# A change to a kernel

A Trainium2 kernel in Tile. Each change is traced through the code before it is run; then its result is given, and at the end why.

## The inputs

From the reference program:

~~~python
D_MODEL = 1024
BATCH = 1
SEQ = 2048
DEPTH = 1
N_META = 16
D_MIX = D_MODEL
D_CONV = D_MIX // 2
CONV_HEADS = 8
CONV_WIDTH = 3
D_RET = D_MIX - D_CONV
RET_HEADS = 4
RET_HEAD_DIM = D_RET // RET_HEADS
CHUNK = 128
ROPE_BASE = 10000.0
EPS = 1e-6
N_PROJ = 8
kernel_name = "hymba_conv_retention_hybrid"
_drawn_inputs = setup_inputs
def setup_inputs(seed: int = 0) -> dict:
    key = jax.random.key(seed)
    ks = jax.random.split(key, 8)
    x = jax.random.normal(ks[0], (BATCH, SEQ, D_MODEL), jnp.float32)
    meta = jax.random.normal(ks[1], (N_META, D_MODEL), jnp.float32)
    norm1_g = 1.0 + 0.02 * jax.random.normal(ks[2], (D_MODEL,), jnp.float32)
    w_in = jax.random.normal(ks[3], (D_MODEL, N_PROJ * D_CONV), jnp.float32) * D_MODEL ** -0.5
    conv_w = jax.random.normal(ks[4], (CONV_WIDTH, D_CONV), jnp.float32) * CONV_WIDTH ** -0.5
    ret_norm_g = 1.0 + 0.02 * jax.random.normal(ks[5], (D_RET,), jnp.float32)
    w_out = jax.random.normal(ks[6], (D_MIX, D_MODEL), jnp.float32) * D_MIX ** -0.5
    final_g = 1.0 + 0.02 * jax.random.normal(ks[7], (D_MODEL,), jnp.float32)
    return {"x": x, "meta": meta, "norm1_g": norm1_g, "w_in": w_in, "conv_w": conv_w,
            "ret_norm_g": ret_norm_g, "w_out": w_out, "final_g": final_g}
def setup_inputs(seed=0):
    import zlib
    import numpy as np
    out = dict(_drawn_inputs(seed))
    spreads = {}
    factors = {'norm1_g': 2.678, 'ret_norm_g': 7.685, 'final_g': 2.863}
    for name, (base, spread) in spreads.items():
        noise = np.random.default_rng([zlib.crc32(name.encode()), seed]).standard_normal(out[name].shape)
        drawn = base * np.exp(spread * noise) if base else spread * noise
        out[name] = __import__('jax').numpy.asarray(drawn.astype(out[name].dtype))
    for name, factor in factors.items():
        out[name] = (out[name] * factor).astype(out[name].dtype)
    return out
~~~

## The kernel

This version passes the check below. Lines that stand in the diff are not repeated here, as marked.

~~~python
from contextlib import ExitStack
import concourse.bass as bass
import concourse.tile as tile
from concourse import mybir
from concourse._compat import with_exitstack
from concourse.masks import make_identity
F32 = mybir.dt.float32
F32R = mybir.dt.float32r
BF16 = mybir.dt.bfloat16
# ... lines 10 to 27 stand in the diff
    freqs = (1.0 / (10000.0 ** (np.arange(half) / half))).astype(np.float32)
    pos = np.arange(NMETA + SEQ, dtype=np.float32)
    ang = (freqs[:, None] * pos[None, :]).astype(np.float64)
    cos, sin = np.cos(ang), np.sin(ang)
    rot = np.stack([np.concatenate([cos, cos], 0), np.concatenate([sin, -sin], 0)], 1)
    lg = np.log(np.float32(1.0) - np.float32(2.0) ** (-5.0 - np.arange(NG, dtype=np.float32)))
    lg = lg.astype(np.float32).astype(np.float64)
    i = np.arange(P, dtype=np.float64)
    causal = (i[None, :] >= i[:, None]).astype(np.float64)
    mask = np.stack([causal * np.exp(-(P + i[:, None] + 1) * g) for g in lg], 1)
    kd = np.stack([np.exp(-(i + 1) * g) for g in lg], 1)
    kd_meta = np.zeros((P, NG))
    kd_meta[:NMETA] = kd[P - NMETA :]
    row = np.stack([np.exp((P + i + 1) * g) * P**-0.5 for g in lg], 1)
    cols = np.concatenate([kd, kd_meta, row, row * row], 1)
    chunk_decay = [float(np.exp(P * g)) for g in lg]
    return {
        "rot": rot.astype(np.float32),
        "mask": mask.astype(np.float32),
        "cols": cols.astype(np.float32),
    }, chunk_decay
@with_exitstack
def hybrid_trunk(ctx: ExitStack, tc: tile.TileContext, t, out: bass.AP, chunk_decay):
    nc = tc.nc
    x = t["x"]
# ... lines 53 to 80 stand in the diff
        nc.vector.tensor_scalar(
# ... lines 82 to 114 stand in the diff
            in1=col.rearrange("p (a c) -> p a c", c=1).broadcast_to([n, a, n]),
            op=ALU.mult,
        )
        rp = ps_misc()
        nc.tensor.matmul(
# ... lines 120 to 397 stand in the diff
    from concourse.bass_utils import run_bass_kernel_spmd
# ... lines 399 to 420 stand in the diff
    nc = bacc.Bacc("TRN2", target_bir_lowering=False, num_devices=1)
    ins, aps = {}, {}
    for name, a in arrays.items():
        a = np.ascontiguousarray(a)
        ins[f"in_{name}"] = a
        aps[name] = nc.dram_tensor(f"in_{name}", a.shape, mybir.dt.from_np(a.dtype), kind="ExternalInput").ap()
    out = nc.dram_tensor("out_y", (SEQ, D), F32, kind="ExternalOutput").ap()
    with tile.TileContext(nc, schedule_with_timeline_sim=True) as tc:
        hybrid_trunk(tc, aps, out, chunk_decay)
    r = run_bass_kernel_spmd(nc, [ins], core_ids=[0])
    return r.results[0]["out_y"].reshape(1, SEQ, D)
~~~

## The check

Each version is built for the chip and then run in the instruction-level simulator with its race detector on. The run must end, and the outputs must be finite and agree with the reference within bounds. A version can fail by a data race, a semaphore race, a deadlock, NaN or inf, wrong values, a read of memory that it has not written, or a refusal by the build. The simulator fills memory that was never written with NaN and refuses most reads of bytes that still belong to an earlier tile. Tile gives a tile its slot at its first write; tiles of one tag take their slots in the order in which the code first writes them, while other ready work may be reordered; a deadlock over slots is found when the kernel is built.

## Change 1, to the kernel above

~~~diff
--- before.py
+++ after.py
@@ -10,18 +10,19 @@
 AF = mybir.ActivationFunctionType
 ALU = mybir.AluOpType
 P = 128
-WB, WR, XR = 4, 2, 2
 D = 1024
 SEQ = 2048
 NMETA = 16
 KT = D // P
 NG = 4
 EPS = 1e-6
-BLK = 512
-NR = SEQ // BLK
-CH = BLK // P
-W0 = NMETA + BLK
+HB = 512
+NR = 2
+BLK = SEQ // NR
+CH = HB // P
+KH = KT // 2
 CX, CB, CC, CG, Q, K, V, RG = range(8)
+RING, RAW, SUMS, GEN, COPIES = 4, 6, 2, 16, 2
 def retention_constants():
     import numpy as np
     half = P // 2
@@ -53,28 +54,102 @@
     const = ctx.enter_context(tc.tile_pool(name="const", bufs=1))
     sb = ctx.enter_context(tc.tile_pool(name="sb", bufs=2))
     ps = ctx.enter_context(tc.tile_pool(name="ps", bufs=4, space=bass.MemoryType.PSUM))
+    dram = ctx.enter_context(tc.tile_pool(name="dram", bufs=1, space=bass.MemoryType.DRAM))
     def ps_proj():
-        return ps.tile([P, BLK], F32, name="pj", tag="pj", bufs=4)
+        return ps.tile([P, HB], F32, name="pj", tag="pj", bufs=4)
     def ps_misc():
-        return ps.tile([P, BLK], F32, name="ms", tag="ms", bufs=4)
+        return ps.tile([P, HB], F32, name="ms", tag="ms", bufs=4)
+    def gen(name="g"):
+        return sb.tile([P, 2 + HB], F32, name=name, tag="g", bufs=GEN)
     def split(hi, lo, src):
         nc.scalar.copy(out=hi, in_=src)
         nc.vector.tensor_tensor(out=lo, in0=src, in1=hi.bitcast(F32), op=ALU.subtract)
-    def weight_unit(src, a, pieces=1):
-        raw = sb.tile([P, a, KT * P // a], F32, name="w_raw", tag="w_raw", bufs=WR)
-        hi = sb.tile([P, a, KT * P // a], F32R, name="w_hi", tag="w_hi", bufs=WB)
-        lo = sb.tile([P, a, KT * P // a], F32R, name="w_lo", tag="w_lo", bufs=WB)
-        src = src.rearrange("p (a b) -> p a b", a=a)
-        n = a // pieces
-        for i in range(pieces):
-            s = slice(i * n, (i + 1) * n)
-            nc.sync.dma_start(raw[:, s], src[:, s])
-            split(hi[:, s], lo[:, s], raw[:, s])
-        return hi, lo
-    def square_sum(src, ss):
-        junk = sb.tile([P, D], BF16, name="junk", tag="junk", bufs=1)
-        n = src.shape[0]
-        nc.scalar.activation(junk[:n], src, AF.Square, accum_out=ss)
+    def add(eng, out, a, b):
+        eng.tensor_tensor(out=out, in0=a, in1=b, op=ALU.add)
+    def sub(eng, out, a, b):
+        eng.tensor_tensor(out=out, in0=a, in1=b, op=ALU.subtract)
+    def stationary(loads):
+        raw = []
+        for load in loads:
+            a = sb.tile([P, HB], F32, name="ra", tag="ra", bufs=RAW)
+            load(a)
+            raw.append(a)
+        a11, a12, a21, a22 = raw
+        def parts(src):
+            hi = sb.tile([P, HB], F32R, name="wh", tag="wh", bufs=RING)
+            lo = sb.tile([P, HB], F32R, name="wl", tag="wl", bufs=RING)
+            split(hi, lo, src)
+            return hi, lo
+        def total(op, a, b):
+            s = sb.tile([P, HB], F32, name="sa", tag="sa", bufs=SUMS)
+            op(nc.gpsimd, s, a, b)
+            return s
+        w = [parts(a11), parts(a12)]
+        s1 = total(add, a21, a22)
+        s2 = total(sub, s1, a11)
+        w += [parts(s2), parts(s1)]
+        w.append(parts(total(sub, a11, a21)))
+        w.append(parts(total(sub, a12, s2)))
+        w.append(parts(a22))
+        return w, raw
+    def moving(blocks):
+        m = [[] for _ in range(7)]
+        for kt in range(KH):
+            b11, b12, b21, b22 = blocks(kt)
+            def parts(i, src):
+                hi = sb.tile([P, HB], F32R, name=f"mh{i}{kt}", tag=f"mh{i}{kt}", bufs=1)
+                lo = sb.tile([P, HB], F32R, name=f"ml{i}{kt}", tag=f"ml{i}{kt}", bufs=1)
+                split(hi, lo, src)
+                m[i].append((hi, lo))
+            def total(eng, a, b):
+                s = sb.tile([P, HB], F32, name="sa", tag="sa", bufs=SUMS)
+                sub(eng, s, a, b)
+                return s
+            parts(0, b11)
+            parts(1, b21)
+            t1 = total(nc.gpsimd, b12, b11)
+            t2 = total(nc.vector, b22, t1)
+            parts(2, t2)
+            parts(3, t1)
+            parts(4, total(nc.gpsimd, b22, b12))
+            parts(5, b22)
+            parts(6, total(nc.vector, b21, t2))
+        return m
+    def quad(loads, m, take, extra=None):
+        w, raw = stationary(loads)
+        if extra:
+            extra(raw)
+        def product(i, bank, first):
+            (wh, wl) = w[i]
+            for kt in range(KH):
+                ks = slice(kt * P, (kt + 1) * P)
+                mh, ml = m[i][kt]
+                for n, (a, b) in enumerate(((wl, mh), (wh, ml), (wh, mh))):
+                    nc.tensor.matmul(
+                        bank, a[:, ks], b, start=first and kt == 0 and n == 0, stop=kt == KH - 1 and n == 2,
+                        skip_group_check=not first,
+                    )
+        def copy(bank):
+            c = sb.tile([P, HB], F32, name="tc", tag="tc", bufs=COPIES)
+            nc.scalar.copy(out=c, in_=bank)
+            return c
+        xb = ps_proj()
+        product(0, xb, True)
+        c = copy(xb)
+        yb = ps_proj()
+        product(1, yb, True)
+        take(0, 0, yb, c)
+        product(2, xb, False)
+        u2 = copy(xb)
+        zb = ps_proj()
+        product(3, zb, True)
+        c = copy(zb)
+        product(4, xb, False)
+        take(1, 1, xb, c)
+        product(5, zb, False)
+        take(0, 1, zb, u2)
+        product(6, xb, False)
+        take(1, 0, xb, None)
     def rsqrt_mean(r, total):
         n, w = total.shape
         v = sb.tile([P, CH], F32, name="rs_v", tag="rs_v", bufs=4)
@@ -82,33 +157,9 @@
             out=v[:n, :w], in0=total, scalar1=1.0 / D, scalar2=EPS, op0=ALU.mult, op1=ALU.add
         )
         nc.gpsimd.tensor_tensor(out=r, in0=v[:n, :w], in1=neg_half[:n, :w], op=ALU.pow)
-    gain = const.tile([P, KT], F32, name="gain")
-    nc.scalar.dma_start(gain, t["norm1_g"])
-    def load_raw(r):
-        src = t["xT0"] if r == 0 else t["xT"][r - 1]
-        w = W0 if r == 0 else BLK
-        rows = []
-        for k in range(0, KT, 2):
-            xr = sb.tile([P, 2, W0], F32, name="xr", tag="xr", bufs=XR)
-            for j in range(2) if r == 0 else [slice(0, 2)]:
-                eng = nc.scalar if r == 0 else nc.sync
-                eng.dma_start(xr[:, j, :w], src[:, k : k + 2, :][:, j, :])
-            rows += [xr[:, 0, :w], xr[:, 1, :w]]
-        return rows
-    def split_x(r, xr):
-        w = W0 if r == 0 else BLK
-        xh = sb.tile([P, KT, W0], F32R, name="xh", tag="xh", bufs=1)
-        xl = sb.tile([P, KT, W0], F32R, name="xl", tag="xl", bufs=1)
-        for k in range(KT):
-            nc.scalar.mul(xh[:, k, :w], xr[k], gain[:, k : k + 1])
-            nc.vector.scalar_tensor_tensor(
-                out=xl[:, k, :w], in0=xr[k], scalar=gain[:, k : k + 1], in1=xh[:, k, :w].bitcast(F32),
-                op0=ALU.mult, op1=ALU.subtract,
-            )
-        return xh, xl
     def spread(col, n, dst):
         a = col.shape[1]
-        diag = sb.tile([P, CH, P], F32, name="diag", tag="y")
+        diag = sb.tile([P, HB], F32, name="rot", tag="rot", bufs=1).rearrange("p (a c) -> p a c", a=CH)
         nc.vector.tensor_tensor(
             out=diag[:n, :a, :n],
             in0=ident[:n, :n].rearrange("p (a c) -> p a c", a=1).broadcast_to([n, a, n]),
@@ -120,278 +171,358 @@
             rp[:, : a * n].rearrange("p (a c) -> p a c", a=a), ones[:n, :], diag[:n, :a, :n], start=True, stop=True
         )
         nc.scalar.copy(out=dst, in_=rp[:, : a * n])
-    def row_factors(r):
-        nm = NMETA if r == 0 else 0
-        w = nm + BLK
-        rr = sb.tile([P, W0], F32, name="rr", tag="rr", bufs=1)
-        rr2 = sb.tile([P, W0], F32, name="rr2", tag="rr2", bufs=1)
-        ys = []
-        if nm:
-            mt = sb.tile([P, D], F32, name="yo", tag="yo", bufs=CH)
-            nc.sync.dma_start(mt[:nm], t["meta"])
-            ss = sb.tile([P, CH], F32, name="ss", tag="ss", bufs=4)
-            square_sum(mt[:nm], ss[:nm, 0:1])
-            rc = sb.tile([P, CH], F32, name="rc", tag="rc")
-            rsqrt_mean(rc[:nm, 0:1], ss[:nm, 0:1])
-            spread(rc[:nm, 0:1], nm, rr[:, :nm])
-        ss = sb.tile([P, CH], F32, name="ss", tag="ss", bufs=4)
-        for c in range(CH):
-            y = sb.tile([P, D], F32, name="yo", tag="yo", bufs=CH)
-            row = r * BLK + c * P
-            nc.sync.dma_start(y, x[row : row + P, :])
-            square_sum(y, ss[:, c : c + 1])
-            ys.append(y)
-        rc = sb.tile([P, CH], F32, name="rc", tag="rc")
-        rsqrt_mean(rc, ss)
-        spread(rc, P, rr[:, nm:w])
-        nc.gpsimd.tensor_tensor(out=rr2[:, :w], in0=rr[:, :w], in1=rr[:, :w], op=ALU.mult)
-        rot_k = sb.tile([P, 2, W0], F32, name="rot_k", tag="rot_k", bufs=1)
-        rot_q = sb.tile([P, 2, W0], F32, name="rot_q", tag="rot_q", bufs=1)
-        p0 = NMETA + r * BLK - nm
-        nc.sync.dma_start(rot_k[:, :, :w], t["rot"][:, :, p0 : p0 + w])
-        for a in range(2):
-            nc.gpsimd.tensor_tensor(out=rot_q[:, a, :w], in0=rot_k[:, a, :w], in1=rr[:, :w], op=ALU.mult)
-            nc.gpsimd.tensor_tensor(out=rot_k[:, a, :w], in0=rot_q[:, a, :w], in1=rr[:, :w], op=ALU.mult)
-        return ys, rr, rr2, rot_k, rot_q
-    def project(section, g, xh, xl, blocks):
-        wh, wl = weight_unit(t["w_in"][section * NG + g], KT)
-        for off, n in blocks:
-            pj = ps_proj()
-            for i, (wt, xt) in enumerate(((wl, xh), (wh, xl), (wh, xh))):
-                for k in range(KT):
-                    nc.tensor.matmul(
-                        pj[:, :n], wt[:, k, :], xt[:, k, off : off + n],
-                        start=i == 0 and k == 0, stop=i == 2 and k == KT - 1,
-                    )
-            yield pj[:, :n], off, n
-    def row_products(acc, lhs_h, lhs_l, units, order, pieces=1):
-        first = True
-        for u in order:
-            wh, wl = weight_unit(units[u], 2, pieces)
-            for pj, off, n in acc:
-                for k in range(2):
-                    kt = 2 * u + k
-                    for i, (lt, wt) in enumerate(((lhs_l, wh), (lhs_h, wl), (lhs_h, wh))):
-                        nc.tensor.matmul(
-                            pj, lt[:, kt, off : off + n], wt[:, k, :],
-                            start=first and k == 0 and i == 0, stop=u == order[-1] and k == 1 and i == 2,
-                        )
-            first = False
-    def values(r, nm, xh, xl):
-        acc = [(ps_proj(), nm + c * P, P) for c in range(CH)]
-        if nm:
-            acc.append((ps_misc()[:nm], 0, nm))
-        row_products(acc, xh, xl, t["w_v"], range(KT // 2), 2 if r == 0 else 1)
-        v = sb.tile([P, CH, BLK], F32, name="v", tag="v", bufs=1)
-        for c in range(CH):
-            nc.scalar.copy(out=v[:, c, :], in_=acc[c][0])
-        vm = None
-        if nm:
-            vm = sb.tile([P, BLK], F32, name="vm", tag="vm", bufs=1)
-            nc.scalar.copy(out=vm[:nm], in_=acc[CH][0])
-        return v, vm
-    conv_carry = [None] * NG
-    state = [None] * NG
-    def conv_group(g, r, nm, xh, xl, rr, rr2, mh, ml):
-        with_meta = [(0, 272), (272, 256)] if nm else [(0, BLK)]
-        plain = [(nm, BLK)]
-        rows = slice(nm, nm + BLK)
-        u = sb.tile([P, 2 + W0], F32, name="u", tag="u")
-        if r == 0:
-            nc.gpsimd.memset(u[:, 0:2], 0.0)
-        else:
-            nc.gpsimd.tensor_copy(out=u[:, 0:2], in_=conv_carry[g])
-        for pj, off, n in project(CC, g, xh, xl, with_meta):
-            nc.vector.tensor_tensor(out=u[:, 2 + off : 2 + off + n], in0=pj, in1=rr2[:, off : off + n], op=ALU.mult)
-        for pj, off, n in project(CX, g, xh, xl, with_meta):
-            s = u[:, 2 + off : 2 + off + n]
-            nc.vector.tensor_tensor(out=s, in0=pj, in1=s, op=ALU.mult)
-        if r < NR - 1:
-            conv_carry[g] = sb.tile([P, 2], F32, name=f"carry{g}", tag=f"carry{g}")
-            nc.gpsimd.tensor_copy(out=conv_carry[g], in_=u[:, nm + BLK : nm + BLK + 2])
-        c = sb.tile([P, BLK], F32, name="mix", tag="mix")
-        nc.scalar.mul(c, u[:, 2 + nm : 2 + nm + BLK], conv_w[:, g, 2:3])
-        for tap in (1, 0):
-            nc.vector.scalar_tensor_tensor(
-                out=c, in0=u[:, tap + nm : tap + nm + BLK], scalar=conv_w[:, g, tap : tap + 1], in1=c,
-                op0=ALU.mult, op1=ALU.add,
-            )
-        sg = sb.tile([P, BLK], F32, name="gate", tag="gate")
-        for pj, _, _ in project(CG, g, xh, xl, plain):
-            nc.vector.tensor_tensor(out=sg, in0=pj, in1=rr[:, rows], op=ALU.mult)
-        nc.scalar.activation(sg, sg, AF.Silu)
-        nc.gpsimd.tensor_tensor(out=sg, in0=sg, in1=rr[:, rows], op=ALU.mult)
-        for pj, _, _ in project(CB, g, xh, xl, plain):
-            nc.vector.tensor_tensor(out=c, in0=pj, in1=c, op=ALU.mult)
-        nc.vector.tensor_tensor(out=c, in0=c, in1=sg, op=ALU.mult)
-        split(mh[:, g, :], ml[:, g, :], c)
-    def rotary(pj, off, n, dst, table):
-        h = P // 2
-        s = slice(off, off + n)
-        rot = sb.tile([P, BLK], F32, name="rot", tag="rot", bufs=1)
-        nc.vector.tensor_tensor(out=dst, in0=pj, in1=table[:, 0, s], op=ALU.mult)
-        nc.vector.tensor_tensor(out=rot[:h, :n], in0=pj[h:], in1=table[h:, 1, s], op=ALU.mult)
-        nc.vector.tensor_tensor(out=rot[h:, :n], in0=pj[:h], in1=table[:h, 1, s], op=ALU.mult)
-        nc.vector.tensor_tensor(out=dst, in0=dst, in1=rot[:, :n], op=ALU.add)
-    def head(h, r, nm, xh, xl, rr, rot_k, rot_q, v, vm, mh, ml):
-        with_meta = [(0, 272), (272, 256)] if nm else [(0, BLK)]
-        plain = [(nm, BLK)]
-        hs = slice(h * P, (h + 1) * P)
-        kT = sb.tile([P, W0], F32, name="kT", tag="kT")
-        for pj, off, n in project(K, h, xh, xl, with_meta):
-            rotary(pj, off, n, kT[:, off : off + n], rot_k)
-        qT = sb.tile([P, BLK], F32, name="qT", tag="qT")
-        for pj, off, n in project(Q, h, xh, xl, plain):
-            rotary(pj, off, n, qT, rot_q)
-        sg = sb.tile([P, BLK], F32, name="gate", tag="gate")
-        for pj, _, _ in project(RG, h, xh, xl, plain):
-            nc.vector.tensor_tensor(out=sg, in0=pj, in1=rr[:, nm : nm + BLK], op=ALU.mult)
-        nc.scalar.activation(sg, sg, AF.Silu)
-        if nm:
-            tp = ps_misc()
-            nc.tensor.transpose(tp[:nm, :P], kT[:, :nm], ident)
-            km = sb.tile([P, P], F32, name="km", tag="km", bufs=1)
-            nc.scalar.mul(km[:nm], tp[:nm, :P], kdm_col[:nm, h : h + 1])
-            up = ps_misc()
-            nc.tensor.matmul(up[:, :P], km[:nm], vm[:nm, hs], start=True, stop=True)
-            state[h] = sb.tile([P, P], F32, name=f"state{h}", tag=f"state{h}", bufs=2)
-            nc.vector.tensor_copy(out=state[h], in_=up[:, :P])
-        tp = ps_misc()
-        for c in range(CH):
-            nc.tensor.transpose(tp[:, c * P : (c + 1) * P], kT[:, nm + c * P : nm + (c + 1) * P], ident)
-        kd = sb.tile([P, CH, P], F32, name="kd", tag="kd")
-        nc.scalar.mul(kd.rearrange("p c d -> p (c d)"), tp, kd_col[:, h : h + 1])
-        sc = ps_misc().rearrange("p (c i) -> p c i", c=CH)
-        for c in range(CH):
-            nc.tensor.matmul(
-                sc[:, c, :], kT[:, nm + c * P : nm + (c + 1) * P], qT[:, c * P : (c + 1) * P], start=True, stop=True
-            )
-        pm = sb.tile([P, CH, P], F32, name="pm", tag="pm", bufs=1)
-        nc.vector.tensor_tensor(out=pm, in0=sc, in1=mask[:, h : h + 1, :].broadcast_to([P, CH, P]), op=ALU.mult)
-        up = ps_misc().rearrange("p (c d) -> p c d", c=CH)
-        for c in range(CH):
-            nc.tensor.matmul(up[:, c, :], kd[:, c, :], v[:, c, hs], start=True, stop=True)
-        states = [state[h]]
-        for c in range(CH if r < NR - 1 else CH - 1):
-            tag = f"state{h}" if c == CH - 1 else "state"
-            nxt = sb.tile([P, P], F32, name=tag, tag=tag, bufs=2 if c == CH - 1 else 6)
-            nc.vector.scalar_tensor_tensor(
-                out=nxt, in0=states[-1], scalar=chunk_decay[h], in1=up[:, c, :], op0=ALU.mult, op1=ALU.add
-            )
-            states.append(nxt)
-        state[h] = states[-1]
-        o = ps_misc().rearrange("p (c e) -> p c e", c=CH)
-        for c in range(CH):
-            nc.tensor.matmul(o[:, c, :], pm[:, c, :], v[:, c, hs], start=True, stop=False)
-            nc.tensor.matmul(o[:, c, :], qT[:, c * P : (c + 1) * P], states[c], start=False, stop=True)
-        st = sb.tile([P, CH, 6], F32, name="st", tag="st")
-        mv = sb.tile([P, CH, 2], F32, name="mv", tag="mv")
-        for c in range(CH):
-            nc.vector.bn_stats(out=st[:, c, :], in_=o[:, c, :])
-        for c in range(CH):
-            nc.vector.bn_aggr(out=mv[:, c, :], in_=st[:, c, :])
-        rs = sb.tile([P, CH, 1], F32, name="rs", tag="rs")
-        nc.vector.tensor_scalar(
-            out=rs, in0=mv[:, :, 1:2], scalar1=row2_col[:, h : h + 1], scalar2=EPS, op0=ALU.mult, op1=ALU.add
-        )
-        rp = sb.tile([P, CH, 1], F32, name="rp", tag="rp")
-        nc.gpsimd.tensor_tensor(out=rp, in0=rs, in1=neg_half.rearrange("p (c a) -> p c a", a=1), op=ALU.pow)
-        nc.vector.tensor_scalar(
-            out=rs, in0=rp, scalar1=row_col[:, h : h + 1], scalar2=None, op0=ALU.mult
-        )
-        y = sb.tile([P, CH, P], F32, name="y", tag="y")
-        for c in range(CH):
-            nc.vector.tensor_scalar(
-                out=y[:, c, :], in0=o[:, c, :], scalar1=mv[:, c, 0:1], scalar2=rs[:, c, :],
-                op0=ALU.subtract, op1=ALU.mult,
-            )
-        yT = ps_misc()
-        for c in range(CH):
-            nc.tensor.transpose(yT[:, c * P : (c + 1) * P], y[:, c, :], ident)
-        m = sb.tile([P, BLK], F32, name="mix", tag="mix")
-        nc.vector.scalar_tensor_tensor(
-            out=m, in0=yT, scalar=ret_g[:, h : h + 1], in1=sg, op0=ALU.mult, op1=ALU.mult
-        )
-        split(mh[:, NG + h, :], ml[:, NG + h, :], m)
-    def output(r, ys, mh, ml):
-        last = r == NR - 1
-        halves = [slice(i * BLK, (i + 1) * BLK) for i in range(2)]
-        ss = [sb.tile([P, CH], F32, name="ss", tag="ss", bufs=4) for _ in range(CH)]
-        def add(c, half, po):
-            cs = halves[half]
-            nc.vector.tensor_tensor(out=ys[c][:, cs], in0=po, in1=ys[c][:, cs], op=ALU.add)
-            junk = sb.tile([P, D], BF16, name="junk", tag="junk", bufs=1)
-            nc.scalar.activation(junk[:, :BLK], ys[c][:, cs], AF.Square, accum_out=ss[c][:, half : half + 1])
-        def finish(c):
-            tot = sb.tile([P, 1], F32, name="tot", tag="tot")
-            nc.vector.tensor_tensor(out=tot, in0=ss[c][:, 0:1], in1=ss[c][:, 1:2], op=ALU.add)
-            rs = sb.tile([P, 1], F32, name="rf", tag="rf")
-            rsqrt_mean(rs, tot)
-            row = r * BLK + c * P
-            for cs in halves if last else [slice(0, D)]:
-                nc.vector.scalar_tensor_tensor(
-                    out=ys[c][:, cs], in0=ys[c][:, cs], scalar=rs, in1=final_g[:, cs], op0=ALU.mult, op1=ALU.mult
-                )
-                nc.sync.dma_start(out[row : row + P, cs], ys[c][:, cs])
-        order = (2, 3, 0, 1)
-        for half in range(2):
-            units = t["w_out"][half]
-            if not (last and half == 1):
-                acc = [(ps_proj(), c * P, P) for c in range(CH)]
-                row_products(acc, mh, ml, units, order)
-                for c in range(CH):
-                    add(c, half, acc[c][0])
-                    if half == 1:
-                        finish(c)
-                continue
-            ws = {u: weight_unit(units[u], 2) for u in order}
-            for c in range(CH):
-                po = ps_proj()
-                tok = slice(c * P, (c + 1) * P)
-                for u in order:
-                    wh, wl = ws[u]
-                    for k in range(2):
-                        kt = 2 * u + k
-                        for i, (lt, wt) in enumerate(((ml, wh), (mh, wl), (mh, wh))):
-                            nc.tensor.matmul(
-                                po, lt[:, kt, tok], wt[:, k, :],
-                                start=u == order[0] and k == 0 and i == 0, stop=u == order[-1] and k == 1 and i == 2,
-                            )
-                add(c, half, po)
-                finish(c)
-    xs = split_x(0, load_raw(0))
+    gain = const.tile([P, KT], F32, name="gain")
+    nc.scalar.dma_start(gain, t["norm1_g"])
     ident = const.tile([P, P], F32, name="ident")
     make_identity(nc, ident)
     ones = const.tile([P, P], F32, name="ones")
     nc.gpsimd.memset(ones, 1.0)
     neg_half = const.tile([P, CH], F32, name="neg_half")
     nc.gpsimd.memset(neg_half, -0.5)
+    meta_s = const.tile([P, KT, NMETA], F32, name="meta_s")
     cols = const.tile([P, 4 * NG], F32, name="cols")
     conv_w = const.tile([P, NG, 3], F32, name="conv_w")
     ret_g = const.tile([P, NG], F32, name="ret_g")
     mask = const.tile([P, NG, P], F32, name="mask")
-    final_g = const.tile([P, D], F32, name="final_g")
     kd_col, kdm_col, row_col, row2_col = (cols[:, NG * i : NG * (i + 1)] for i in range(4))
+    def raw_slice(src):
+        a = sb.tile([P, HB], F32, name="ra", tag="ra", bufs=RAW)
+        nc.sync.dma_start(a, src)
+        return a
+    def normalise(a, kt, rr):
+        nc.vector.scalar_tensor_tensor(
+            out=a, in0=a, scalar=gain[:, kt : kt + 1], in1=rr, op0=ALU.mult, op1=ALU.mult
+        )
+        return a
+    def factors_first(src):
+        slices, acc = [], None
+        for kt in range(KT):
+            a = gen("x0")[:, :HB]
+            (nc.sync if kt % 2 else nc.scalar).dma_start(a, src(kt))
+            slices.append(a)
+        for kt in range(KT):
+            sq = sb.tile([P, HB], F32, name="tc", tag="tc", bufs=COPIES)
+            nc.scalar.activation(sq, slices[kt], AF.Square)
+            if acc is None:
+                acc = sq
+            else:
+                add(nc.vector, sq, sq, acc)
+                acc = sq
+        ss = ps_misc()
+        for c in range(CH):
+            nc.tensor.matmul(ss[:, c : c + 1], acc[:, c * P : (c + 1) * P], ones[:, 0:1], start=True, stop=True)
+        rc = sb.tile([P, CH], F32, name="rc", tag="rc")
+        rsqrt_mean(rc, ss[:, :CH])
+        return slices, rc
+    def factors(r, j):
+        ss = sb.tile([P, 2, CH], F32, name="ss", tag="ss")
+        for c in range(CH):
+            row = r * BLK + j * HB + c * P
+            for half in range(2):
+                a = gen("xk")[:, :HB]
+                nc.sync.dma_start(a, x[row : row + P, half * HB : (half + 1) * HB])
+                junk = sb.tile([P, HB], BF16, name="junk", tag="junk", bufs=1)
+                nc.scalar.activation(junk, a, AF.Square, accum_out=ss[:, half, c : c + 1])
+        add(nc.vector, ss[:, 0, :], ss[:, 0, :], ss[:, 1, :])
+        rc = sb.tile([P, CH], F32, name="rc", tag="rc")
+        rsqrt_mean(rc, ss[:, 0, :])
+        return rc
+    def row_factors(r):
+        rr = sb.tile([P, BLK], F32, name="rr", tag="rr", bufs=1)
+        for j in range(2):
+            spread(factors(r, j), P, rr[:, j * HB : (j + 1) * HB])
+        return rr
+    def moving_x(r, rr):
+        def blocks(kt):
+            return [
+                normalise(raw_slice(t["xT"][r, j, k]), k, rr[:, j * HB : (j + 1) * HB])
+                for k in (kt, kt + KH)
+                for j in range(2)
+            ]
+        return moving(blocks)
+    def first_moving_x():
+        rr = sb.tile([P, BLK], F32, name="rr", tag="rr", bufs=1)
+        sl = []
+        for j in range(2):
+            s, rc = factors_first(lambda kt: t["xT"][0, j, kt])
+            sl.append(s)
+            spread(rc, P, rr[:, j * HB : (j + 1) * HB])
+        def blocks(kt):
+            return [
+                normalise(sl[j][k], k, rr[:, j * HB : (j + 1) * HB]) for k in (kt, kt + KH) for j in range(2)
+            ]
+        return moving(blocks)
+    def normalise_meta():
+        w = KT * NMETA
+        raw = gen("mt")[:, :w].rearrange("p (k c) -> p k c", k=KT)
+        nc.sync.dma_start(raw, t["metaT"])
+        sq = gen("sq")[:, :w].rearrange("p (k c) -> p k c", k=KT)
+        nc.vector.tensor_tensor(out=sq, in0=raw, in1=raw, op=ALU.mult)
+        ss = ps_misc()
+        for kt in range(KT):
+            nc.tensor.matmul(ss[:NMETA, 0:1], sq[:, kt, :], ones[:, 0:1], start=kt == 0, stop=kt == KT - 1)
+        rc = sb.tile([P, CH], F32, name="rc", tag="rc")
+        rsqrt_mean(rc[:NMETA, 0:1], ss[:NMETA, 0:1])
+        rm = sb.tile([P, NMETA], F32, name="rm", tag="rm", bufs=1)
+        spread(rc[:NMETA, 0:1], NMETA, rm)
+        for kt in range(KT):
+            nc.vector.scalar_tensor_tensor(
+                out=meta_s[:, kt, :], in0=raw[:, kt, :], scalar=gain[:, kt : kt + 1], in1=rm,
+                op0=ALU.mult, op1=ALU.mult,
+            )
+    def meta_products(raw, dst):
+        pm = ps_misc()
+        for i in range(2):
+            for kt in range(KT):
+                w = raw[2 * i + kt // KH]
+                ks = slice(kt % KH * P, (kt % KH + 1) * P)
+                nc.tensor.matmul(
+                    pm[:, i * NMETA : (i + 1) * NMETA], w[:, ks], meta_s[:, kt, :], start=kt == 0, stop=kt == KT - 1
+                )
+        nc.scalar.copy(out=dst.rearrange("p i c -> p (i c)"), in_=pm[:, : 2 * NMETA])
+    def w_loads(n):
+        return [lambda a, i=i: nc.sync.dma_start(a, t["w_in"][n, i]) for i in range(4)]
+    mixed = [
+        dram.tile([2, 2, 2, P, KH, P], F32, name=f"mixed{b}", tag=f"mixed{b}") for b in range(SEQ // HB)
+    ]
+    def store_mixed(r, j, kt, m):
+        d = mixed[2 * r + j]
+        nc.sync.dma_start(
+            d[:, :, kt // KH, :, kt % KH, :].rearrange("a i p c -> p a i c"),
+            m.rearrange("p (a i c) -> p a i c", a=2, i=2),
+        )
+    conv_carry = [None] * NG
+    state = [None] * NG
+    def conv_group(g, r, m):
+        u = [gen("u") for _ in range(2)]
+        mp = sb.tile([P, 2, NMETA], F32, name="mp", tag="mp")
+        held = [None]
+        def take(i, j, pp, c):
+            s = u[j][:, 2:]
+            if c is None:
+                nc.vector.tensor_tensor(out=s, in0=pp, in1=s, op=ALU.mult)
+            elif i == 1:
+                add(nc.vector, c, pp, c)
+                held[0] = c
+            else:
+                add(nc.vector, s, pp, c)
+                if j == 1:
+                    nc.gpsimd.tensor_tensor(out=s, in0=s, in1=held[0], op=ALU.mult)
+        quad(w_loads(2 * (NG + g)), m, take, (lambda raw: meta_products(raw, mp)) if r == 0 else None)
+        if r == 0:
+            nc.gpsimd.tensor_tensor(
+                out=u[0][:, 0:2], in0=mp[:, 0, NMETA - 2 :], in1=mp[:, 1, NMETA - 2 :], op=ALU.mult
+            )
+        else:
+            nc.gpsimd.tensor_copy(out=u[0][:, 0:2], in_=conv_carry[g])
+        nc.gpsimd.tensor_copy(out=u[1][:, 0:2], in_=u[0][:, HB : HB + 2])
+        if r < NR - 1:
+            conv_carry[g] = sb.tile([P, 2], F32, name=f"carry{g}", tag=f"carry{g}", bufs=1)
+            nc.gpsimd.tensor_copy(out=conv_carry[g], in_=u[1][:, HB : HB + 2])
+        cs, sgs = [], [None, None]
+        for j in range(2):
+            c = gen("c")[:, :HB]
+            nc.scalar.mul(c, u[j][:, 2:], conv_w[:, g, 2:3])
+            for tap in (1, 0):
+                nc.vector.scalar_tensor_tensor(
+                    out=c, in0=u[j][:, tap : tap + HB], scalar=conv_w[:, g, tap : tap + 1], in1=c,
+                    op0=ALU.mult, op1=ALU.add,
+                )
+            cs.append(c)
+        def take(i, j, pp, c):
+            if i == 0:
+                sgs[j] = gen("sg")[:, :HB]
+                add(nc.vector, sgs[j], pp, c)
+                nc.scalar.activation(sgs[j], sgs[j], AF.Silu)
+                nc.gpsimd.tensor_tensor(out=cs[j], in0=cs[j], in1=sgs[j], op=ALU.mult)
+                return
+            if c is not None:
+                add(nc.vector, c, pp, c)
+                pp = c
+            nc.vector.tensor_tensor(out=cs[j], in0=pp, in1=cs[j], op=ALU.mult)
+        quad(w_loads(2 * (NG + g) + 1), m, take)
+        for j in range(2):
+            store_mixed(r, j, g, cs[j])
+    def rotary(a, table):
+        h = P // 2
+        w = a.shape[1]
+        rot = sb.tile([P, HB], F32, name="rot", tag="rot", bufs=1)
+        nc.vector.tensor_tensor(out=rot[:h, :w], in0=a[h:], in1=table[h:, 1, :], op=ALU.mult)
+        nc.vector.tensor_tensor(out=rot[h:, :w], in0=a[:h], in1=table[:h, 1, :], op=ALU.mult)
+        nc.vector.tensor_tensor(out=a, in0=a, in1=table[:, 0, :], op=ALU.mult)
+        add(nc.vector, a, a, rot[:, :w])
+    def head(h, r, m, rot_t):
+        k, v = [None, None], [None, None]
+        tables = [rot_t[:, :, NMETA + j * HB : NMETA + (j + 1) * HB] for j in range(2)]
+        mp = sb.tile([P, 2, NMETA], F32, name="mp", tag="mp")
+        def take(i, j, pp, c):
+            d = gen("kv")[:, :HB]
+            if c is None:
+                nc.scalar.copy(out=d, in_=pp)
+            else:
+                add(nc.vector, d, pp, c)
+            if i == 0:
+                rotary(d, tables[j])
+                k[j] = d
+            else:
+                v[j] = d
+        quad(w_loads(2 * h), m, take, (lambda raw: meta_products(raw, mp)) if r == 0 else None)
+        if r == 0:
+            rotary(mp[:, 0, :], rot_t[:, :, :NMETA])
+            tp = ps_misc()
+            nc.tensor.transpose(tp[:NMETA, :P], mp[:, 0, :], ident)
+            nc.tensor.transpose(tp[:NMETA, P : 2 * P], mp[:, 1, :], ident)
+            kvm = sb.tile([P, 2 * P], F32, name="kvm", tag="kvm", bufs=1)
+            nc.scalar.mul(kvm[:NMETA, :P], tp[:NMETA, :P], kdm_col[:NMETA, h : h + 1])
+            nc.scalar.copy(out=kvm[:NMETA, P:], in_=tp[:NMETA, P : 2 * P])
+            up = ps_misc()
+            nc.tensor.matmul(up[:, :P], kvm[:NMETA, :P], kvm[:NMETA, P:], start=True, stop=True)
+            state[h] = sb.tile([P, P], F32, name=f"state{h}", tag=f"state{h}", bufs=1)
+            nc.vector.tensor_copy(out=state[h], in_=up[:, :P])
+        states = [state[h]]
+        vt = []
+        for j in range(2):
+            tp = ps_misc()
+            for c in range(CH):
+                nc.tensor.transpose(tp[:, c * P : (c + 1) * P], k[j][:, c * P : (c + 1) * P], ident)
+            kd = gen("kd")[:, :HB]
+            nc.scalar.mul(kd, tp, kd_col[:, h : h + 1])
+            tp = ps_misc()
+            for c in range(CH):
+                nc.tensor.transpose(tp[:, c * P : (c + 1) * P], v[j][:, c * P : (c + 1) * P], ident)
+            vj = gen("vj")[:, :HB]
+            nc.scalar.copy(out=vj, in_=tp)
+            vt.append(vj)
+            last = r == NR - 1 and j == 1
+            up = ps_misc()
+            for c in range(CH - last):
+                cs = slice(c * P, (c + 1) * P)
+                nc.tensor.matmul(up[:, cs], kd[:, cs], vj[:, cs], start=True, stop=True)
+            for c in range(CH - last):
+                keep = j == 1 and c == CH - 1
+                tag = f"state{h}" if keep else "state"
+                nxt = sb.tile([P, P], F32, name=tag, tag=tag, bufs=1 if keep else 2 * CH)
+                nc.vector.scalar_tensor_tensor(
+                    out=nxt, in0=states[-1], scalar=chunk_decay[h], in1=up[:, c * P : (c + 1) * P],
+                    op0=ALU.mult, op1=ALU.add,
+                )
+                states.append(nxt)
+        q, sg = [None, None], [None, None]
+        def take(i, j, pp, c):
+            d = gen("qg")[:, :HB]
+            if c is not None:
+                add(nc.vector, d, pp, c)
+            if i == 0:
+                rotary(d, tables[j])
+                q[j] = d
+            else:
+                nc.scalar.activation(d, pp if c is None else d, AF.Silu)
+                sg[j] = d
+        quad(w_loads(2 * h + 1), m, take)
+        state[h] = states[-1]
+        for j in range(2):
+            sc = ps_misc()
+            for c in range(CH):
+                cs = slice(c * P, (c + 1) * P)
+                nc.tensor.matmul(sc[:, cs], k[j][:, cs], q[j][:, cs], start=True, stop=True)
+            pm = gen("pm")[:, :HB]
+            nc.vector.tensor_tensor(
+                out=pm.rearrange("p (c i) -> p c i", c=CH), in0=sc.rearrange("p (c i) -> p c i", c=CH),
+                in1=mask[:, h : h + 1, :].broadcast_to([P, CH, P]), op=ALU.mult,
+            )
+            o = ps_misc()
+            for c in range(CH):
+                cs = slice(c * P, (c + 1) * P)
+                nc.tensor.matmul(o[:, cs], pm[:, cs], vt[j][:, cs], start=True, stop=False)
+                nc.tensor.matmul(o[:, cs], q[j][:, cs], states[j * CH + c], start=False, stop=True)
+            st = sb.tile([P, CH, 6], F32, name="st", tag="st")
+            mv = sb.tile([P, CH, 2], F32, name="mv", tag="mv")
+            for c in range(CH):
+                nc.vector.bn_stats(out=st[:, c, :], in_=o[:, c * P : (c + 1) * P])
+            for c in range(CH):
+                nc.vector.bn_aggr(out=mv[:, c, :], in_=st[:, c, :])
+            rs = sb.tile([P, CH, 1], F32, name="rs", tag="rs")
+            nc.vector.tensor_scalar(
+                out=rs, in0=mv[:, :, 1:2], scalar1=row2_col[:, h : h + 1], scalar2=EPS, op0=ALU.mult, op1=ALU.add
+            )
+            rp = sb.tile([P, CH, 1], F32, name="rp", tag="rp")
+            nc.gpsimd.tensor_tensor(out=rp, in0=rs, in1=neg_half.rearrange("p (c a) -> p c a", a=1), op=ALU.pow)
+            nc.vector.tensor_scalar(out=rs, in0=rp, scalar1=row_col[:, h : h + 1], scalar2=None, op0=ALU.mult)
+            y = gen("y")[:, :HB]
+            for c in range(CH):
+                cs = slice(c * P, (c + 1) * P)
+                nc.vector.tensor_scalar(
+                    out=y[:, cs], in0=o[:, cs], scalar1=mv[:, c, 0:1], scalar2=rs[:, c, :],
+                    op0=ALU.subtract, op1=ALU.mult,
+                )
+            yT = ps_misc()
+            for c in range(CH):
+                cs = slice(c * P, (c + 1) * P)
+                nc.tensor.transpose(yT[:, cs], y[:, cs], ident)
+            nc.vector.scalar_tensor_tensor(
+                out=sg[j], in0=yT, scalar=ret_g[:, h : h + 1], in1=sg[j], op0=ALU.mult, op1=ALU.mult
+            )
+            store_mixed(r, j, KH + h, sg[j])
+    def output(pair, m, final_g):
+        d = mixed[pair // 2]
+        loads = [
+            lambda a, i=i, k=k: nc.sync.dma_start(a.rearrange("p (k c) -> p k c", k=KH), d[pair % 2, i, k])
+            for i in range(2)
+            for k in range(2)
+        ]
+        ys = [[None, None], [None, None]]
+        ss = sb.tile([P, 2, 2], F32, name="so", tag="so")
+        for i in range(2):
+            for j in range(2):
+                y = gen("yo")[:, :HB]
+                row = (2 * pair + i) * P
+                nc.sync.dma_start(y, x[row : row + P, j * HB : (j + 1) * HB])
+                ys[i][j] = y
+        def take(i, j, pp, c):
+            y = ys[i][j]
+            if c is not None:
+                add(nc.gpsimd, y, y, c)
+            add(nc.vector, y, pp, y)
+            junk = sb.tile([P, HB], BF16, name="junk", tag="junk", bufs=1)
+            nc.scalar.activation(junk, y, AF.Square, accum_out=ss[:, i, j : j + 1])
+        quad(loads, m, take)
+        for i in range(2):
+            tot = sb.tile([P, 1], F32, name="tot", tag="tot")
+            add(nc.vector, tot, ss[:, i, 0:1], ss[:, i, 1:2])
+            rs = sb.tile([P, 1], F32, name="rf", tag="rf")
+            rsqrt_mean(rs, tot)
+            row = (2 * pair + i) * P
+            for j in range(2):
+                cs = slice(j * HB, (j + 1) * HB)
+                y = ys[i][j]
+                nc.vector.scalar_tensor_tensor(
+                    out=y, in0=y, scalar=rs, in1=final_g[:, cs], op0=ALU.mult, op1=ALU.mult
+                )
+                nc.sync.dma_start(out[row : row + P, cs], y)
+    m = first_moving_x()
+    normalise_meta()
+    nc.sync.dma_start(cols, t["cols"])
+    nc.sync.dma_start(conv_w, t["conv_w"])
+    nc.sync.dma_start(ret_g, t["ret_norm_g"])
+    nc.sync.dma_start(mask, t["mask"])
     for r in range(NR):
-        nm = NMETA if r == 0 else 0
-        xh, xl = xs
-        v, vm = values(r, nm, xh, xl)
-        ys, rr, rr2, rot_k, rot_q = row_factors(r)
-        if r == 0:
-            nc.sync.dma_start(cols, t["cols"])
-            nc.sync.dma_start(conv_w, t["conv_w"])
-            nc.sync.dma_start(ret_g, t["ret_norm_g"])
-            nc.sync.dma_start(mask, t["mask"])
-            nc.sync.dma_start(final_g, t["final_g"].partition_broadcast(P))
-        mh = sb.tile([P, KT, BLK], F32R, name="mh", tag="mh", bufs=1)
-        ml = sb.tile([P, KT, BLK], F32R, name="ml", tag="ml", bufs=1)
+        rot_t = sb.tile([P, 2, NMETA + BLK], F32, name="rot_t", tag="rot_t", bufs=1)
+        p0 = r * BLK
+        nc.sync.dma_start(rot_t, t["rot"][:, :, p0 : p0 + NMETA + BLK])
         for h in range(NG):
-            head(h, r, nm, xh, xl, rr, rot_k, rot_q, v, vm, mh, ml)
+            head(h, r, m, rot_t)
+        rr = row_factors(r + 1) if r < NR - 1 else None
         for g in range(NG):
-            conv_group(g, r, nm, xh, xl, rr, rr2, mh, ml)
+            conv_group(g, r, m)
         if r < NR - 1:
-            xs = split_x(r + 1, load_raw(r + 1))
-        output(r, ys, mh, ml)
+            m = moving_x(r + 1, rr)
+    def blocks(kt):
+        return [raw_slice(t["w_out"][k, j]) for k in (kt, kt + KH) for j in range(2)]
+    m = moving(blocks)
+    final_g = sb.tile([P, BLK], F32, name="final_g", tag="rr", bufs=1)
+    nc.sync.dma_start(final_g, t["final_g"].partition_broadcast(P))
+    for pair in range(SEQ // (2 * P)):
+        output(pair, m, final_g)
 def kernel(x, meta, norm1_g, w_in, conv_w, ret_norm_g, w_out, final_g):
     import numpy as np
     import concourse.bacc as bacc
@@ -399,22 +530,20 @@
     tables, chunk_decay = retention_constants()
     x = np.asarray(x).reshape(SEQ, D)
     meta, w_in, w_out = np.asarray(meta), np.asarray(w_in), np.asarray(w_out)
-    x_t = x.reshape(NR, BLK, KT, P).transpose(0, 3, 2, 1)
-    x_t0 = np.concatenate([meta, x[:BLK]], 0).reshape(NMETA + BLK, KT, P).transpose(2, 1, 0)
-    w_feat = w_in.reshape(KT, P, 8 * NG, P).transpose(2, 1, 0, 3).reshape(8 * NG, P, KT * P)
-    w_val = w_in[:, V * BLK : (V + 1) * BLK].reshape(KT // 2, 2, P, BLK).transpose(0, 2, 1, 3)
-    w_cols = w_out.reshape(KT // 2, 2, P, 2, BLK).transpose(3, 0, 2, 1, 4)
+    x_t = x.reshape(NR, 2, HB, KT, P).transpose(0, 1, 3, 4, 2)
+    pairs = [(K, V), (Q, RG)], [(CC, CX), (CG, CB)]
+    tiles = [[s * NG + g for s in pair] for kind in pairs for g in range(NG) for pair in kind]
+    w_tiles = w_in.reshape(2, KH, P, 8 * NG, P).transpose(3, 0, 2, 1, 4).reshape(8 * NG, 2, P, HB)
+    w_quads = np.stack([w_tiles[pair] for pair in tiles]).reshape(len(tiles), 4, P, HB)
     arrays = {
         "x": x,
-        "xT0": x_t0,
-        "xT": x_t[1:],
-        "meta": meta,
+        "xT": x_t,
+        "metaT": meta.reshape(NMETA, KT, P).transpose(2, 1, 0),
         "norm1_g": np.asarray(norm1_g).reshape(KT, P).transpose(1, 0),
-        "w_in": w_feat,
-        "w_v": w_val.reshape(KT // 2, P, 2 * BLK),
+        "w_in": w_quads,
         "conv_w": np.asarray(conv_w).reshape(3, NG, P).transpose(2, 1, 0),
         "ret_norm_g": np.asarray(ret_norm_g).reshape(NG, P).transpose(1, 0),
-        "w_out": w_cols.reshape(2, KT // 2, P, 2 * BLK),
+        "w_out": w_out.reshape(KT, P, 2, HB).transpose(0, 2, 1, 3),
         "final_g": np.asarray(final_g),
         **tables,
     }
~~~

### Trace

**Step 1, the hunks.**
- Constants: NR=2, BLK=1024, HB=512, KH=4; rings RING 4, RAW 6, SUMS 2, GEN 16, COPIES 2.
- Helpers: `stationary`, `moving` and `quad` replace `weight_unit` and the projections. Tags: ra, wh, wl, sa, mh/ml (56 tiles), tc; PSUM pj and ms, 4 banks each.
- `spread`: its diagonal moves to tag rot.
- Row factors: x is normalised before projection; meta goes through `meta_s`.
- `conv_group`, `head`, `output`: four-result callbacks, a DRAM tile `mixed`, `state{h}` with bufs=1, `final_g` on tag rr.
- Host: new layouts xT, metaT, w_in quads, w_out tiles.

**Step 2, algebra of `quad`.** Order of w: A11, A12, S2=A21+A22-A11, S1=A21+A22, A11-A21, A12-S2, A22. Order of m: B11, B21, T2=B22-T1, T1=B12-B11, B22-B12, B22, B21-T2.
- xb=A11B11, copied; yb=A12B21; `take(0, 0, yb, c)` gives C11.
- xb += S2T2, copied as u2. zb=S1T1, copied as c. xb += (A11-A21)(B22-B12); with c that is C22.
- zb += (A12-S2)B22; with u2 that is C12.
- xb += A22(B21-T2) gives C21, with c None.

This is Winograd's form, signs included.

**Step 3, PSUM accumulation.** Does `product(2, xb, False)` really add? The first product uses start at kt=0, n=0, which clears and then sets the bits of the bank; `last_mm` has no effect on them, as the Trainium skill's PSUM page says, and ScalarE reads leave them alone. No other matmul targets xb's bank while the tile lives, so the 12 matmuls of each later product add. The copy or `take` before each continuation is a tracked read of the same tile, so the write follows it.

**Step 4, wh/wl slots.** Seven `parts` are emitted before product 0, with 4 slots. The fifth split waits for w[0], which product 0 releases; that needs only w[0] and m[0], on TensorE. The sixth waits on product 1, the seventh on product 2. The ScalarE copy of xb comes later in code than the fifth split, but is ready work and may pass it. The order "parts 1-4, product 0, part 5, product 1, part 6, product 2, part 7" keeps each tag's own order, so a schedule exists.

sa, 2 slots: s1, s2; the third takes s1's after part 4; the fourth, which reads s2, takes the third's after part 5. `moving` has the same shape: t1, t2, then t1's slot after `parts(3, t1)`. No circle. ra: 4 live of 6.

**Step 5, tc and g.** Three copies per quad in 2 slots: the third needs the first, read by take(0,0) already. In `conv_group`, `held[0] = c` lives until take(0,1), which precedes the next quad's copy; u2 dies there too. g: `first_moving_x` holds 16 x0 tiles, exactly GEN, and nothing else takes g until `moving` consumes them. In `head` the most live, in code order, is k 2, vj 2, q/sg 4 = 8. `output` holds 4 per pair.

**Step 6, `state{h}` with bufs=1.** At r=0 the meta state fills the only slot; the kept state (j=1, c=3) needs it. Its last other reader is the `o` matmul with `states[0]`, written after the second quad. Does that matmul need the kept state? It needs pm, q[0], vt[0]; indices reach states[7], while the kept one is states[8]. So it runs first, and the waiting update holds one ms bank (up) while sc and o use two more: 3 of 4. At r=1 `CH - last` is 3 for j=1, so no new `state{h}`. "state": 7 per head in 8.

**Step 7, bytes per partition**, padded to 32.
- mh/ml 56×2048 = 114688; wh/wl 16384; ra 12288; sa 4096: 147456.
- g 16×2080 = 33280; tc 4096; rot 2048; rr 4096: 190976.
- rot_t 2×1040×4 = 8320; junk 1024; state 4096; state{h} 2048; kvm 1024: 207488.
- const: gain 32, ident 512, ones 512, neg_half 32, meta_s 512, cols 64, conv_w 64, ret_g 32, mask 2048 = 3808: 211296.
- carry 128, rm 64, mp 256, st 192, mv 64, rs 64, rp 64, rs_v 128, rc 64, ss 64, so 64, tot 64, rf 64 = 1280: 212576.

The Trainium skill's SBUF page gives about 208 KiB usable, 212992. It fits by 416 bytes, if that approximate limit is exact.

**Step 8, layouts.** `tiles` runs heads first: index 2h is (K,V), 2h+1 is (Q,RG), 8+2g is (CC,CX), 9+2g is (CG,CB), matching `w_loads`. `w_tiles[pair]` is [feature, k half], so i=0..3 is a11, a12, a21, a22. xT[r,j,k] is [128,512]. `mixed[2*r+j]` splits 512 tokens as (a i c); conv fills kt 0-3 and heads kt 4-7, so all bytes are written before `output` reads `d[pair % 2, i, k]`, and these are tile accesses that Tile orders. Rows `(2 * pair + i) * P` agree for pair 0, 3 and 7.

**Step 9, conv and rotary.** (0,0) writes CC into u[0]; (1,1) holds CX; (0,1) finishes u[1]; (1,0) multiplies u[0]. u[0][:,0:2] comes from meta columns 14, 15; u[1][:,0:2] from u[0][:,512:514], the last two tokens. The carry is written once, at r=0. Gating with CG and CB covers both j. Rotary tables start at 16+512j within a slice starting at 1024r; the end is 2064, the table's length. Both SBUF inputs of each half product start at the same partition (64 or 0), so the Vector page's quadrant hang does not arise.

**Step 10, operand rules.** Each VectorE take has one PSUM input. GpSimd operands are `c`, `held`, `s`, `mp`, `v`: SBUF all. `sc`, `tp`, `up` columns that are read are written; the fourth column of the last `up` is neither. In `factors_first`, start on each column clears bits, not data, of earlier columns. `meta_products` finishes one column range before starting the other.

**Step 11, reused single slots.** rr for r=1 waits for the first `moving`; `final_g` takes that slot after `moving_x(1)`. rot_t and mh/ml are rewritten after their last readers, in code order. The hi/lo split keeps three products; Winograd's sums cost only a few rounding steps.

**Step 12, weighing.** No certain fault was found. The riskiest new access is the kept `state{h}` on a slot still to be read, closed by `states[j * CH + c]` never reaching index 8; next is the seven-in-four ring, closed by product 0 needing only the first entry. The remaining doubt is the 416 bytes of space and the builder's handling of blocked splits. The forecast is a pass.

Verdict before the run: it passes the check (chance of passing: 79 in 100).

### Result

The version passed the check.

## Why change 1 passed

A near version read memory that it had not written, or went out of bounds:

~~~text
RuntimeError: Attempt to read data for sbuf tensor u_2418 (id: 535) accessed memory that's potentially conflicting with
  - xk_2340 (line 63, id: 499)
~~~

From that version to this one:

~~~diff
--- before.py
+++ after.py
@@ -297,13 +297,16 @@
         u = [gen("u") for _ in range(2)]
         mp = sb.tile([P, 2, NMETA], F32, name="mp", tag="mp")
+        held = [None]
         def take(i, j, pp, c):
             s = u[j][:, 2:]
-            if i == 0:
+            if c is None:
+                nc.vector.tensor_tensor(out=s, in0=pp, in1=s, op=ALU.mult)
+            elif i == 1:
+                add(nc.vector, c, pp, c)
+                held[0] = c
+            else:
                 add(nc.vector, s, pp, c)
-                return
-            if c is not None:
-                add(nc.vector, c, pp, c)
-                pp = c
-            nc.vector.tensor_tensor(out=s, in0=pp, in1=s, op=ALU.mult)
+                if j == 1:
+                    nc.gpsimd.tensor_tensor(out=s, in0=s, in1=held[0], op=ALU.mult)
         quad(w_loads(2 * (NG + g)), m, take, (lambda raw: meta_products(raw, mp)) if r == 0 else None)
         if r == 0:
~~~

`quad` hands its results back in the order (0,0), (1,1), (0,1), (1,0). In `conv_group`, CX for j=1 therefore arrives at (1,1), before (0,1) has put CC into `u[1]`.

The passing version keeps `add(nc.vector, c, pp, c)` in `c` and stores `held[0] = c`. Then (0,1) writes `s` by `add(nc.vector, s, pp, c)` and only afterwards multiplies by `held[0]`. For j=0 the order is natural: (0,0) writes `u[0]` and (1,0) multiplies it. The held copy survives: of three `tc` tiles in 2 slots, the third takes the slot of the first, read at (0,0), while `u2` keeps the other.

The near version's `take` multiplied at once for i=1: `out=s, in0=pp, in1=s`. At (1,1) that read of `u[1]` was also its first write there, so nothing had filled it. Its message names `u_2418` against `xk_2340`: both tiles come from `gen`, tag g, and `xk` is made only in `factors`, called before the conv groups at r=0. The pair is likely `u[1]` of an early group.

The rule is the check's own: most reads of bytes still belonging to an earlier tile are refused. A chip run was not run.

The trace in hindsight. The forecast was right. Step 9 decided it: "(1,1) holds CX; (0,1) finishes u[1]" gives the saving order, and step 5 closes the life of `held[0]`; neither says that `u[1]` is unwritten at (1,1), and step 12 ranks other accesses as riskiest.

Step 10 is false in "GpSimd operands are `c`, `held`, `s`, `mp`, `v`": the list omits, among others, `y` in `output`, `cs[j]` and `sgs[j]`, `conv_carry[g]`, and the raw slices in `total`. All are SBUF, so its conclusion stands.

The byte sum recounts to 212576, leaving about 250 bytes. The run settles that this space suffices and that the builder found a schedule for the blocked splits.

To carry over. When products are reordered, as in Winograd's form, list the order in which each result reaches its callback and check that any in-place multiply finds its tile already written.
